# A change to a kernel

A Trainium2 kernel in raw Bass. Each change is traced through the code before it is run; then its result is given, and at the end why.

## The inputs

From the reference program:

~~~python
D_MODEL = 1024
BATCH = 1
SEQ = 512
DEPTH = 2
N_MIXERS = 2
CONV_CHANNELS = D_MODEL
CONV_WIDTH = 31
HEAD_DIM = 64
HEADS_PER_GROUP = 4
DILATION_PAIRS = ((128, 1), (512, 4), (2048, 16))
N_GROUPS = len(DILATION_PAIRS)
N_HEADS = N_GROUPS * HEADS_PER_GROUP
D_ATTN = N_HEADS * HEAD_DIM
N_BUCKETS = 32
REL_MAX_DISTANCE = 2048
D_FF = -(-8 * D_MODEL // (3 * 256)) * 256
EPS = 1e-6
N_CONV_LAYERS = (DEPTH + 1) // 2
N_ATTN_LAYERS = DEPTH // 2
NEG_INF = -1e30
DEPTH_2 = 1
RET_HEADS = 8
DSA_HEADS = 8
RET_WIDTH = RET_HEADS * HEAD_DIM
DSA_WIDTH = DSA_HEADS * HEAD_DIM
MIX_WIDTH = RET_WIDTH + DSA_WIDTH
IDX_HEADS = 8
IDX_DIM = 64
TOPK_MAX = 256
RET_CHUNK = 128
Q_BLOCK = 128
D_FF_2 = 2816
CONV_WIDTH_2 = 3
ROPE_THETA = 10000.0
IN_SIZES = (RET_WIDTH, RET_WIDTH, RET_WIDTH, RET_WIDTH,
            DSA_WIDTH, HEAD_DIM, HEAD_DIM,
            IDX_HEADS * IDX_DIM, IDX_DIM, IDX_HEADS)
_drawn_inputs = setup_inputs
def setup_inputs(seed=0):
    out = dict(first_inputs(seed))
    for name, value in second_inputs(seed + 1).items():
        if name != "x":
            out[name + "_2"] = value
    return out
def setup_inputs(seed=0):
    import zlib
    import numpy as np
    out = dict(_drawn_inputs(seed))
    spreads = {}
    factors = {'conv_b_pw1': 2.685,
     'conv_ln_b': 3.103,
     'mix_norm_post_2': 3.507,
     'ffn_norm_pre_2': 3.483,
     'ffn_norm_post_2': 5.084,
     'conv_b_2': 7.058}
    for name, (base, spread) in spreads.items():
        noise = np.random.default_rng([zlib.crc32(name.encode()), seed]).standard_normal(out[name].shape)
        drawn = base * np.exp(spread * noise) if base else spread * noise
        out[name] = __import__('jax').numpy.asarray(drawn.astype(out[name].dtype))
    for name, factor in factors.items():
        out[name] = (out[name] * factor).astype(out[name].dtype)
    return out
~~~

## The kernel

This version passes the check below. Parts that the changes do not touch are left out, as marked.

~~~python
import concourse.bass as bass
from concourse import mybir
from concourse.alu_op_type import AluOpType as ALU
from contextlib import ExitStack
F32 = mybir.dt.float32
F32R = mybir.dt.float32r
ACT = mybir.ActivationFunctionType
AX = mybir.AxisListType
P = 128
SEQ = 512
D_MODEL = 1024
DT = D_MODEL // P
CONV_WIDTH = 31
FF_TILES = 22
FF_HALF = FF_TILES // 2
# ... lines 16 to 25 left out
VECS = [("norm_mix0", 8), ("norm_mix1", 8), ("norm_ffn0", 8), ("norm_ffn1", 8), ("final", 8),
        ("b_pw1", 16), ("w_dw", CONV_WIDTH * 8), ("b_dw", 8), ("ln_g", 8), ("ln_b", 8), ("b_pw2", 8),
        ("mix_pre", 8), ("mix_post", 8), ("ffn_pre", 8), ("ffn_post", 8), ("conv3_w", 3 * 44), ("conv3_b", 44), ("masks", 8)]
# ... lines 29 to 39 left out
HD = 64
GROUP_HEADS = 4
BUCKETS = 32
NEG = -1e30
# ... lines 44 to 59 stand in the diff
        if 2 * t < GROUP_HEADS:
            jobs.append((t, [(0, 0, 128, [0]), (1, 128, 256, [0, 1])]))
            jobs.append((t, [(2, 0, 256, [1, 2]), (3, 256, 256, [2, 3])]))
        else:
# ... lines 64 to 80 left out
INP_KINDS = ["kv", "iq", "iq", "aq", "aq", "rk", "rq", "rv", "rk", "rq", "rv", "rg", "rg"]
INP_BANKS = [(2, 3), (0, 1), (6, 7)] + [(0, 1)] * 9 + [(0, 3)]
ROPE_UNITS = [j for j, k in enumerate(INP_KINDS) if k in ("iq", "rq", "rk", "aq")]
RAW_UNITS = [0] + ROPE_UNITS
SLOTS = 16
STAT_AT = SLOTS + 5
KV_AT = 2 * SLOTS + 4
# ... lines 88 to 98 left out
        self.name, self.n, self.kt, self.base = name, n, kt, base
# ... lines 100 to 102 left out
    def v(self, mult=1, add=0):
# ... lines 104 to 127 left out
def build(nc, a, out):
    layers, base = {}, 0
# ... lines 130 to 140 left out
    with ctx:
# ... lines 142 to 151 left out
        X = sb("X", [P, DT, SEQ])
# ... lines 153 to 163 left out
        R = sb("R", [P, SEQ])
        STD = sb("STD", [P, SEQ])
        ss_at = top[0]
        SSUM = sb("SSUM", [P, SEQ])
        SQ = sb("SQ", [P, 2, SEQ])
# ... lines 169 to 171 left out
        T_hid = sb("T_hid", [P, SEQ])
        FG = sb("FG", [P, DT])
# ... lines 174 to 179 left out
        PADDED = SEQ + CONV_WIDTH - 1 + 2
        U = sb("U", [P, DT, PADDED], at=arena)
        CV = sb("CV", [P, DT, SEQ], at=arena + 2 * FF_HALF * SEQ * 4)
# ... lines 183 to 199 left out
        onehot = sb("onehot", [BUCKETS + 1, 3, DIAG], at=h_at)
        table = sb("table", [BUCKETS + 1, 12], at=h_at + 4608)
        fvec = sb("fvec", [GROUP_HEADS, 3, DIAG], at=h_at + 8192)
        Y = sb("Y", [P, DT, SEQ], at=arena + 45056)
        GP = sb("GP", [P, 2, SEQ + 2], at=arena + 61440)
        AQ = sb("AQ", [P, 4, SEQ], at=arena)
        RQK = sb("RQK", [P, 8, SEQ], at=arena + 8192)
        RVT = sb("RVT", [P, 4, SEQ], at=arena + 24576)
        IQ = sb("IQ", [P, 4, SEQ], at=arena + 32768)
        OA = sb("OA", [P, 4, SEQ], at=arena + 32768)
        E2 = sb("E2", [P, 2, SEQ], at=arena + 40960)
        CS = sb("CS", [P, 2, SEQ], at=arena + 45056)
# ... lines 212 to 216 left out
        ISC = sb("ISC", [P, 3, SEQ], at=arena + 59392)
# ... lines 218 to 220 left out
        WK = sb("WK", [P, SEQ], at=arena + 65536)
# ... lines 222 to 225 left out
        NEGMAX = sb("NEGMAX", [P, 2, 2], at=arena + 69824)
        DEN = sb("DEN", [P, 2, 2], at=arena + 69856)
        RDEN = sb("RDEN", [P, 2, 2], at=arena + 69888)
# ... lines 229 to 235 stand in the diff
        D_lo = [sb(f"D_lo{i}", [P, CHUNK, P], F32R, at=w_at + 11264 * (3 + i) + 8192) for i in range(3)]
        tap_hi = sb("tap_hi", [P, CONV_WIDTH * DT], F32R, at=arena + 68352)
        tap_lo = sb("tap_lo", [P, CONV_WIDTH * DT], F32R, at=arena + 69344)
        T4 = [T_g, T_u, T_act, T_hid]
        LN_SQ = [SQ[:, 0, :], SQ[:, 1, :], T_u[:], T_act[:]]
        FIRST_SQ = [SSUM[:], SQ[:, 0, :], SQ[:, 1, :], T_g[:], T_u[:], T_act[:], T_hid[:], R[:]]
        bias_scratch = nc.dram_tensor("bias_scratch", (P, 12, DIAG), F32, kind="Internal").ap()
        bias_rows = nc.dram_tensor("bias_rows", (12, DIAG), F32, kind="Internal").ap()
        PS = [ctx.enter_context(nc.psum_tensor(f"PS{i}", [P, SEQ], F32)) for i in range(8)]
        AUX = PS[4:8]
        def vec(name, j, n=1):
            o = vec_at[name]
            if isinstance(j, At):
                return vecs[:, bass.ds(j.v(1, o), 1)]
            return vecs[:, o + j:o + j + 1]
        ident, ones, swap, dup, dupswap, headsum = (cmat[:, i, :] for i in range(6))
# ... lines 252 to 276 left out
        def sem(name):
            return ctx.enter_context(nc.semaphore(name))
        x_in = [sem(f"x_in{i}") for i in range(4)]
        vec_in = sem("vec_in")
# ... lines 281 to 289 left out
        acc_ready = sem("acc_ready")
        acc_free = sem("acc_free")
# ... lines 292 to 295 left out
        ss_made = sem("ss_made")
        stat_ready = sem("stat_ready")
        std_made = sem("std_made")
# ... lines 299 to 306 stand in the diff
        gate_in = sem("gate_in")
        gate_act = sem("gate_act")
        hid_made = sem("hid_made")
        hid_hi_made = sem("hid_hi_made")
        hid_lo_made = sem("hid_lo_made")
        pads_set = sem("pads_set")
        glu_made = sem("glu_made")
        conv_step = sem("conv_step")
        conv_made = sem("conv_made")
        ln_sum = sem("ln_sum")
# ... lines 317 to 419 left out
        conv_pe = sem("conv_pe")
        conv_pe_taken = sem("conv_pe_taken")
# ... lines 422 to 429 left out
        def _(sp):
# ... lines 431 to 445 left out
            def swap_halves(j):
                r = ROPE_UNITS.index(j)
                for i in range(2):
# ... lines 449 to 451 left out
                    src = T4[2 * (j % 2) + i]
# ... lines 453 to 513 left out
        def _(pe):
            def after(made, base):
                return lambda k: (made, base + k + 1)
            def product(b, kt, half, k, x_hi, x_lo, bank=None, first=0, last=None):
                dst = PS[2 * b + half if bank is None else bank]
# ... lines 519 to 549 left out
            def rms_sum(n):
# ... lines 551 to 553 left out
                nc.tensor.matmul(AUX[0][:], ones, SSUM[:], start=True, stop=True).then_inc(stat_ready, 1)
            def token_sum(n):
                pe.wait_ge(std_made, n)
                for part in range(3):
# ... lines 558 to 561 left out
                    src = (SSUM, SQ[:, 0, :], SQ[:, 1, :])[part]
# ... lines 563 to 566 left out
            def first_sum():
                pe.wait_ge(ss_made, SS_ADDS[MIX0])
                for b in range(4):
                    last = nc.tensor.matmul(AUX[0][:, b:b + 1], tokens(SSUM, b), ones[:, 0:1], start=(b == 0), stop=(b == 3))
                last.then_inc(stat_ready, 1)
            def token_spread(bank, made):
                for b in range(4):
                    last = nc.tensor.matmul(tokens(bank, b), R4[:, b:b + 1].to_broadcast([P, P]), ident, start=True, stop=True)
                last.then_inc(made, 1)
            def linear(name, x_hi=H_hi, x_lo=H_lo, ready=None, norm=None, beside_last=None):
                L = layers[name]
                def step(j):
                    first = j.i is None and j.c == 0
                    last = j.i is None and j.c == L.n - 1
                    unit(L, j, x_hi, x_lo, ready if first else None, None, beside_last if last else None)
# ... lines 582 to 585 left out
            def bias_products():
                pe.wait_ge(tab_in, 32)
                pe.wait_ge(pads_set, 2)
                pe.wait_ge(const2_in, 16)
                pe.wait_ge(acc_free, layers["pw2"].base)
                for g in range(3):
                    nc.tensor.matmul(PS[1 + g][0:GROUP_HEADS, 0:DIAG], table[:, GROUP_HEADS * g:GROUP_HEADS * (g + 1)],
                                     onehot[:, g, :], start=True, stop=True).then_inc(fvec_ps, 1)
            def conv_tap(n):
                m, t = PE_TAPS[n]
                p = [x for x, _ in PE_TILES].index(m)
                c, x = n // CHUNK, n % CHUNK
                if n == 0:
                    pe.wait_ge(std_made, 1)
# ... lines 600 to 612 stand in the diff
                    pe.wait_ge(first_lo, 1)
                if k == DT // 2:
                    pe.wait_ge(w_lo, 1)
                pe.wait_ge(h_lo_made, k + 1)
                for half in range(2):
                    last = product(0, L.kt, half, k, H_hi, H_lo)
                    if k == L.kt - 1:
                        last.then_inc(acc_ready, 1)
            for j in range(1, L.n):
                pe.wait_ge(w_lo, j + 1)
                if j >= 2:
                    pe.wait_ge(acc_free, j - 1)
                for half in range(2):
                    for k in range(L.kt):
                        last = product(j % 2, L.kt, half, k, H_hi, H_lo)
                        if k == L.kt - 1:
                            last.then_inc(acc_ready, 1)
                        g = SLOTS * j + 8 * half + k
                        if g == SUM0_AT:
                            first_sum()
# ... lines 633 to 646 stand in the diff
                if m == LN_PAIR:
                    pe.wait_ge(xc_made, DT + 1)
                else:
                    pe.wait_ge(xc_sq, m + 1)
                nc.tensor.matmul(PS[1][:], ones, LN_SQ[m % 4], start=(n == 0), stop=(n == len(LN_SUMS) - 1)).then_inc(ln_var_ready, 1)
            linear("pw2", HID_hi, HID_lo, ready=after(ln_lo_made, 0))
            def three_units(L):
                pe.wait_ge(w_lo, L.base + 2)
                pe.wait_ge(acc_free, L.base)
                for k in range(L.kt + 1):
                    if k < L.kt:
                        pe.wait_ge(h_lo_made, H_BASE[FFN_PRE] + k + 1)
                        for half in range(2):
                            last = product(L.base % 2, L.kt, half, k, H_hi, H_lo)
                            if k == L.kt - 1:
                                last.then_inc(acc_ready, 1)
                    if k:
                        last = product(1 - L.base % 2, L.kt, 0, k - 1, H_hi, H_lo)
                        if k == L.kt:
                            last.then_inc(acc_ready, 1)
                for k in range(L.kt):
                    last = product(1 - L.base % 2, L.kt, 1, k, H_hi, H_lo)
                    if k == L.kt - 1:
                        last.then_inc(acc_ready, 1)
                    if k == 3:
                        pe.wait_ge(ss_made, SS_BASE[FFN_PRE] + SS_ADDS[FFN_PRE])
                        pe.wait_ge(std_made, FFN_PRE)
                        for b in range(4):
                            tok = nc.tensor.matmul(AUX[0][:, b:b + 1], tokens(SSUM, b), ones[:, 0:1], start=(b == 0), stop=(b == 3))
                        tok.then_inc(stat_ready, 1)
                pe.wait_ge(w_lo, L.base + 3)
                for half in range(2):
                    for k in range(L.kt):
                        last = product(L.base % 2, L.kt, half, k, H_hi, H_lo, 6 + half)
                        if k == L.kt - 1:
                            last.then_inc(acc_ready, 1)
# ... lines 683 to 735 left out
            def dilated_values(n):
# ... lines 737 to 742 left out
                for x, (blk, c, key) in enumerate(ch):
                    first = x == 0 or ch[x - 1][0] != blk
                    end = x + 1 == len(ch) or ch[x + 1][0] != blk
# ... lines 746 to 867 left out
            def rv_transposes(n):
# ... lines 869 to 871 left out
                src = T4[(2 if n < 2 else 0) + n % 2]
# ... lines 873 to 982 left out
        def _(act):
# ... lines 984 to 992 left out
            def h_hi(n, gain, m):
# ... lines 994 to 997 left out
                dst = H_hi[:, bass.ds(m.v(), 1), :].rearrange("p o n -> p (o n)")
                src = X[:, bass.ds(m.v(), 1), :].rearrange("p o n -> p (o n)")
                scale = vec(gain, m) if gain is not None else FG[:, bass.ds(m.v(), 1)]
                nc.scalar.activation(dst, src, ACT.Copy, scale=scale).then_inc(h_hi_made, 1)
            def square(n, m, src=None):
                if src is None:
                    src = X[:, bass.ds(m.v(), 1), :].rearrange("p o n -> p (o n)")
# ... lines 1005 to 1012 left out
                dst = SSUM[:] if first else SQ[:, m.parity, :]
                nc.scalar.activation(dst, src, ACT.Square).then_inc(sq_made, 1)
                if n == FINAL:
                    dst = SSUM2[:] if first else SQ2[:, m.parity, :]
                    if m.i is not None or m.c >= 3:
                        act.wait_ge(ssum2, m.v(1, -2))
                    nc.scalar.activation(dst, src, ACT.Square, scale=vec("final", m)).then_inc(ssum2_sq, 1)
            def token_std(n):
                act.wait_ge(stat_ready, n + 1)
                nc.scalar.activation(STD4[:], AUX[0][:, 0:4], ACT.Sqrt, bias=epst[:], scale=1.0 / D_MODEL).then_inc(std_made, 1)
            def std(n):
                act.wait_ge(stat_ready, n + 1)
                nc.scalar.activation(STD[:], AUX[0][:], ACT.Sqrt, bias=epst[:], scale=1.0 / D_MODEL).then_inc(std_made, 1)
# ... lines 1026 to 1029 left out
            nc.scalar.activation(W_hi[0][:, 0:FIRST_COLS], W_raw[0][:, 0:FIRST_COLS], ACT.Copy).then_inc(w_half, 1)
            for m in range(0, DT, 2):
                if m == 2:
                    act.wait_ge(raw_in[0], 16)
                    nc.scalar.activation(W_hi[0][:, FIRST_COLS:2 * FIRST_COLS], W_raw[0][:, FIRST_COLS:2 * FIRST_COLS],
                                         ACT.Copy).then_inc(w_hi, 1)
# ... lines 1036 to 1042 left out
            first_square(DT - 2)
            first_square(DT - 1)
            act.wait_ge(vec_in, 16)
            act.dma_start(cmat[:, 2:9, :], a["cmat"][:, 2:9, :]).then_inc(const2_in, 16)
# ... lines 1047 to 1056 stand in the diff
                if p >= 2:
                    act.wait_ge(conv_pe, PE_ENDS[p - 2])
                n = SEQ + CONV_WIDTH - 1
                nc.scalar.activation(UP_hi[:, p % 2, 0:n], U[:, m, 0:n], ACT.Copy).then_inc(u_hi, 1)
            def diagonals(c):
                if c == 0:
                    act.wait_ge(w_parts, 2)
                if c >= 3:
                    act.wait_ge(conv_pe, CHUNK * (c - 2))
                for x, (m, t) in enumerate(PE_TAPS[CHUNK * c:CHUNK * (c + 1)]):
                    for dst, tap in ((D_hi, tap_hi), (D_lo, tap_lo)):
                        w = tap[:, t * DT + m:t * DT + m + 1].bitcast(F32)
                        last = nc.scalar.activation(dst[c % 3][:, x, :], ident, ACT.Copy, scale=w)
                last.then_inc(diag_made, 1)
            def glu_gate(j):
                act.wait_ge(gate_in, j + 1)
                nc.scalar.activation(T_act[:], T_g[:], ACT.Sigmoid, bias=vec("b_pw1", At(DT + j))).then_inc(gate_act, 1)
            def beside_pw1(g):
                j, s = divmod(g, SLOTS)
                if s == 0:
                    if j == 1:
                        token_std(MIX0)
                        warm_table(ACT.Sigmoid)
                        act.wait_ge(r_ps, TOKEN_NORMS.index(MIX0) + 1)
                        nc.scalar.activation(R[:], AUX[1][:], ACT.Copy).then_inc(r_copied, 1)
                        split_hi(act, L, At(0))
# ... lines 1083 to 1106 stand in the diff
            act.wait_ge(fvec_made, 3)
            act.dma_start(bias_rows.rearrange("(g h) d -> h g d", h=GROUP_HEADS), fvec[:]).then_inc(rows_out, 16)
            warm_table(ACT.Sqrt)
            for m in range(DT):
# ... lines 1111 to 1113 left out
                nc.scalar.activation(LN_SQ[m % 4], CV[:, m, :], ACT.Square).then_inc(xc_sq, 1)
            act.wait_ge(ln_var_ready, len(LN_SUMS))
            nc.scalar.activation(STD[:], PS[1][:], ACT.Sqrt, bias=epst[:], scale=1.0 / D_MODEL).then_inc(ln_std, 1)
            warm_table(ACT.Silu)
            for m in range(DT):
                act.wait_ge(ln_scaled, m + 1)
                nc.scalar.activation(CV[:, m, :], CV[:, m, :], ACT.Silu, bias=vec("ln_b", m), scale=vec("ln_g", m)).then_inc(ln_act, 1)
                act.wait_ge(ln_act, m + 1)
                nc.scalar.activation(HID_hi[:, m, :], CV[:, m, :], ACT.Copy).then_inc(ln_hi_made, 1)
# ... lines 1123 to 1165 left out
            def hid_hi(j, q0):
                act.wait_ge(hid_made, j.v(1, q0 + 1))
                dst = HID_hi[:, bass.ds(j.v(), 1), :].rearrange("p o n -> p (o n)")
# ... lines 1169 to 1175 left out
            def load_bias():
                act.wait_ge(scr_out, 16)
                t = bias_scratch.tensor
                def diagonals(h, rows, n):
                    return bass.AP(t, h * DIAG + rows - 1, [[12 * DIAG - 1, rows], [DIAG, GROUP_HEADS], [1, n]])
# ... lines 1181 to 1241 left out
            def raw_copy(j, half):
                i = RAW_UNITS.index(j)
                act.wait_ge(acc_ready, 2 * (L.base + j) + half + 1)
                if j == 0:
                    dst = A2[half]
                else:
                    dst = T4[2 * (j % 2) + half]
# ... lines 1249 to 1252 left out
                nc.scalar.activation(dst[:], PS[INP_BANKS[j][half]][:], ACT.Copy,
                                     scale=-HD ** -0.5 if INP_KINDS[j] == "aq" else 1.0).then_inc(raw_made, 1)
            def index_relu(p):
# ... lines 1256 to 1267 left out
                for n in (2 * p, 2 * p + 1):
                    h = n % 8
                    act.wait_ge(idx_rel, n + 1)
                    dst = buf[n % 4] if h else ISC[:, b - 1, 0:w]
                    nc.scalar.activation(dst, buf[n % 4], ACT.Copy, scale=IW[:, b, h:h + 1]).then_inc(idx_w, 1)
            def dsa_exp(n):
                w = P * (DSA_JOBS[n][0] + 1)
                act.wait_ge(a_nm, 2 * n + 2)
                for i in range(2):
                    if n:
                        act.wait_ge(a_pt_ps, 2 * n - 1 + i)
                    nc.scalar.activation(E2[:, i, 0:w], PS[2 + i][:, 0:w], ACT.Exp, scale=-1.0,
                                         bias=NEGMAX[:, n % 2, i:i + 1], accum_out=DEN[:, n % 2, i:i + 1]).then_inc(a_e, 1)
# ... lines 1281 to 1355 left out
            def mixed_hi(k):
                if k < 4:
                    act.wait_ge(gated, k + 1)
                    nc.scalar.activation(H_hi[:, k, :], RQK[:, k, :], ACT.Copy).then_inc(m_hi_made, 1)
                else:
                    act.wait_ge(acc_ready, 2 * (L.base + L.n))
                    act.wait_ge(oa_made, 16)
                    nc.scalar.activation(H_hi[:, k, :], OA[:, k - 4, :], ACT.Copy).then_inc(a_hi_made, 1)
# ... lines 1364 to 1376 left out
            def conv_gate_steps(name, j0, norm=None):
                L, q0 = layers[name], gu_base[name]
                def step(j):
                    if norm is None or j.i is not None or j.c != 1:
                        split_hi(act, L, j)
                    if j.i is None and j.c == 0 and norm is not None:
                        token_std(norm)
                        split_hi(act, L, At(1))
                        act.wait_ge(r_ps, TOKEN_NORMS.index(norm) + 1)
                        nc.scalar.activation(R[:], AUX[1][:], ACT.Copy).then_inc(r_copied, 1)
                    q = q0 - 44
                    for i, y in enumerate((T_g, T_u)):
                        act.wait_ge(g3_in, j.v(2, 2 * q + 1 + i))
                        nc.scalar.activation(y[:], GP[:, i, 2:SEQ + 2], ACT.Identity, scale=vec("conv3_w", j.plus(88 + 22 * i + j0)),
                                             bias=vec("conv3_b", j.plus(22 * i + j0))).then_inc(c3_y, 1)
# ... lines 1392 to 1396 left out
            add_steps("dn2a")
            conv_gate_steps("gu2b", 11)
            y_squares("dn2b", FFN_POST)
# ... lines 1400 to 1406 stand in the diff
                if m >= DT - POOL_LAST:
                    act.wait_ge(x_pool, m - DT + POOL_LAST + 1)
                else:
# ... lines 1410 to 1412 left out
        def _(pool):
            nc.gpsimd.memset(epst[:], EPS).then_inc(eps_set, 1)
            nc.gpsimd.memset(eps2t[:], EPS * EPS).then_inc(eps_set, 1)
            nc.gpsimd.memset(U[:, :, 0:CONV_WIDTH - 1], 0.0).then_inc(pads_set, 1)
            pool.wait_ge(pads_set, 1)
            def add_square(n, m):
# ... lines 1419 to 1423 left out
                nc.gpsimd.tensor_tensor(SSUM[:], SSUM[:], SQ[:, m.parity, :], ALU.add).then_inc(ss_made, 1)
                if n == FINAL:
                    pool.wait_ge(ssum2_sq, m.v(1, 1))
                    if m.i is not None or m.c >= 2:
                        pool.wait_ge(ssum2, m.v(1, -1))
# ... lines 1429 to 1447 stand in the diff
            add_squares(FFN0)
            add_squares(MIX1)
            pool.wait_ge(std_made, MIX1 + 1)
            nc.gpsimd.memset(B2[:], NEG).then_inc(pads_set, 1)
# ... lines 1452 to 1454 left out
            def rope(j):
                r = ROPE_UNITS.index(j)
                dst = {"iq": IQ, "rq": RQK, "rk": RQK, "aq": AQ}[INP_KINDS[j]]
# ... lines 1458 to 1460 left out
                for i in range(2):
# ... lines 1462 to 1465 left out
                    nc.gpsimd.tensor_tensor(dst[:, m0 + i, :], dst[:, m0 + i, :], TS[i][:], ALU.add).then_inc(rope_made, 1)
            def kv_rotated():
                pool.wait_ge(cr_made, 2)
                for i, dst in enumerate((KK, II)):
                    pool.wait_ge(kv_in[i], 96)
                    nc.gpsimd.tensor_tensor(dst[:], dst[:], CS[:, 0, :], ALU.mult).then_inc(kv_rot, 1)
                    nc.gpsimd.tensor_tensor(TSK[:, i, :], TSK[:, i, :], CS[:, 1, :], ALU.mult).then_inc(kv_rot, 1)
                    pool.wait_ge(kv_rot, 2 * i + 2)
                    nc.gpsimd.tensor_tensor(dst[:], dst[:], TSK[:, i, :], ALU.add).then_inc(kv_made, 1)
            def index_sum(b):
                w = P * (b + 1)
                buf = (SQ[:, 0, 0:w], SQ[:, 1, 0:w], DEC[:, 0, 0:w], DEC[:, 1, 0:w])
                for h in range(1, 8):
# ... lines 1479 to 1481 left out
                    nc.gpsimd.tensor_tensor(ISC[:, b - 1, 0:w], ISC[:, b - 1, 0:w], buf[n % 4], ALU.add).then_inc(isc_made, 1)
# ... lines 1483 to 1493 left out
                add_square(FFN_PRE, At(m))
            nc.gpsimd.memset(GP[:, :, 0:2], 0.0).then_inc(pads_set, 1)
            add_squares(FFN_POST)
# ... lines 1497 to 1505 stand in the diff
            dve.wait_ge(gain_in, 16)
            def h_lo(n, gain, m):
                dve.wait_ge(h_hi_made, m.v(1, H_BASE[n] + 1))
                dst = H_lo[:, bass.ds(m.v(), 1), :].rearrange("p o n -> p (o n)")
                hi = H_hi[:, bass.ds(m.v(), 1), :].rearrange("p o n -> p (o n)").bitcast(F32)
                src = X[:, bass.ds(m.v(), 1), :].rearrange("p o n -> p (o n)")
                scale = vec(gain, m) if gain is not None else FG[:, bass.ds(m.v(), 1)]
                nc.vector.scalar_tensor_tensor(out=dst, in0=src, scalar=scale, in1=hi, op0=ALU.mult,
                                               op1=ALU.subtract).then_inc(h_lo_made, 1)
            def rms(n):
                dve.wait_ge(std_made, n + 1)
                nc.vector.reciprocal(R[:], STD[:]).then_inc(r_made, 1)
                dve.wait_ge(r_made, n + 1)
            def split_lo(L, j):
                u = j.plus(L.base + 2)
# ... lines 1521 to 1532 left out
            def first_add(m):
# ... lines 1534 to 1536 left out
                nc.vector.tensor_tensor(SSUM[:], SSUM[:], FIRST_SQ[m], ALU.add).then_inc(ss_made, 1)
# ... lines 1538 to 1547 left out
            first_add(5)
            lo_of(At(1), kts[1])
            first_add(6)
            first_add(7)
# ... lines 1552 to 1591 stand in the diff
                n = SEQ + CONV_WIDTH - 1
                nc.vector.tensor_tensor(UP_lo[:, p % 2, 0:n], U[:, m, 0:n], UP_hi[:, p % 2, 0:n].bitcast(F32),
                                        ALU.subtract).then_inc(u_lo, 1)
            dve.wait_ge(w_parts, 1)
            nc.vector.tensor_tensor(tap_lo[:], vecs[:, vec_at["w_dw"]:vec_at["w_dw"] + CONV_WIDTH * DT],
# ... lines 1597 to 1599 left out
            dve.wait_ge(pads_set, 1)
            for j in range(L.n):
                u = At(L.base + j)
                if j == 0:
                    dve.wait_ge(std_made, MIX0 + 1)
                    nc.vector.reciprocal(R4[:], STD4[:]).then_inc(r_made, 1)
                    dve.wait_ge(r_copied, COPIED_NORMS.index(MIX0) + 1)
                dve.wait_ge(acc_ready, u.v(2, 2))
# ... lines 1608 to 1610 left out
                nc.vector.tensor_tensor(T_g[:], PS[2 * b + 1][:], R[:], ALU.mult).then_inc(gate_in, 1)
                if j:
                    dve.wait_ge(glu_made, j)
                nc.vector.tensor_tensor(T_u[:], PS[2 * b][:], R[:], ALU.mult).then_inc(acc_free, 1)
                dve.wait_ge(gate_act, j + 1)
                dve.wait_ge(acc_free, j + 1)
                nc.vector.scalar_tensor_tensor(out=U[:, j, HALO:HALO + SEQ], in0=T_u[:], scalar=vec("b_pw1", j),
                                               in1=T_act[:], op0=ALU.add, op1=ALU.mult).then_inc(glu_made, 1)
                if j < L.n - 1:
                    if j:
# ... lines 1621 to 1638 stand in the diff
                                               op0=ALU.mult, op1=ALU.add).then_inc(xc_made, 1)
            dve.wait_ge(xc_sq, LN_PAIR + 2)
            nc.vector.tensor_tensor(LN_SQ[LN_PAIR % 4], LN_SQ[LN_PAIR % 4], LN_SQ[LN_PAIR % 4 + 1], ALU.add).then_inc(xc_made, 1)
            split_lo(L, At(L.n - 1))
            dve.wait_ge(ln_std, 1)
            nc.vector.reciprocal(T_g[:], STD[:]).then_inc(ln_r, 1)
            dve.wait_ge(ln_r, 1)
            def ln_scale(m):
                nc.vector.tensor_tensor(CV[:, m, :], CV[:, m, :], T_g[:], ALU.mult).then_inc(ln_scaled, 1)
            for m in range(3):
                ln_scale(m)
            for m in range(DT):
# ... lines 1651 to 1653 left out
                nc.vector.tensor_tensor(HID_lo[:, m, :], CV[:, m, :], HID_hi[:, m, :].bitcast(F32),
                                        ALU.subtract).then_inc(ln_lo_made, 1)
            def add_steps(name, x0, norm=None, gain=None, bias=None):
                L = layers[name]
                def step(j):
                    u = j.plus(L.base)
                    b = u.parity
                    for half in range(2):
                        m = At(2 * j.c + half, None if j.i is None else j.i * 2)
                        dve.wait_ge(acc_ready, u.v(2, half + 1))
                        x = X[:, bass.ds(m.v(), 1), :].rearrange("p o n -> p (o n)")
                        if bias is None:
                            i = nc.vector.tensor_tensor(x, x, PS[2 * b + half][:], ALU.add)
                        else:
                            i = nc.vector.scalar_tensor_tensor(out=x, in0=PS[2 * b + half][:], scalar=vec(bias, m),
# ... lines 1669 to 1674 left out
                    nc.vector.sem_inc(acc_free, 1)
# ... lines 1676 to 1720 left out
            def logits(n):
# ... lines 1722 to 1728 left out
                for i in range(2):
# ... lines 1730 to 1736 left out
                    else:
                        w = SEQ // nb
                        bias = (B0, B1, B2)[g][:, h % GROUP_HEADS:h % GROUP_HEADS + 1, :].to_broadcast([P, nb, w])
# ... lines 1740 to 1843 left out
            def taken(j, half):
                dve.wait_ge(acc_ready, 2 * (L.base + j) + half + 1)
                kind, bank = INP_KINDS[j], PS[INP_BANKS[j][half]]
                if kind == "kv":
                    dve.wait_ge(kv_in[half], 96)
                    dst, scale = A2[half][:], R
                elif j in ROPE_UNITS:
                    dve.wait_ge(raw_made, 2 * RAW_UNITS.index(j) + half + 1)
                    m = 4 * (kind == "rk") + 2 * (kind in INP_KINDS[:j]) + half
                    dst, scale = {"iq": IQ, "rq": RQK, "rk": RQK, "aq": AQ}[kind][:, m, :], CS[:, 0, :]
                else:
# ... lines 1855 to 1858 left out
                    dst, scale = T4[2 * (j % 2) + half][:], R
# ... lines 1860 to 1893 left out
            def index_mask(b):
                dve.wait_ge(isc_made, 7 * b)
                dst = ISC[:, b - 1, b * P:(b + 1) * P]
                nc.vector.scalar_tensor_tensor(out=dst, in0=later, scalar=-3.0e38, in1=dst, op0=ALU.mult,
                                               op1=ALU.add).then_inc(isc_mask, 1)
            def choose(n):
                b, i = 1 + n // 16, n % 16
                w = P * (b + 1)
                src = ISC[:, b - 1, 0:w] if i == 0 else WK[:, 0:w]
# ... lines 1903 to 1981 left out
            def mixed_lo(k):
                if k < 4:
                    dve.wait_ge(m_hi_made, k + 1)
                    src, made = RQK[:, k, :], m_lo_made
                else:
                    dve.wait_ge(a_hi_made, k - 3)
                    src, made = OA[:, k - 4, :], a_lo_made
# ... lines 1989 to 2168 left out
    at = {"q": 0, "k": 768, "v": 1536}
# ... lines 2170 to 2204 left out
~~~

## The check

Each version is built for the chip and then run in the instruction-level simulator with its race detector on. The run must end, and the outputs must be finite and agree with the reference within bounds. A version can fail by a data race, a semaphore race, a deadlock, NaN or inf, wrong values, a read of memory that it has not written, or a refusal by the build. The simulator fills memory that was never written with NaN and refuses most reads of bytes that still belong to an earlier tile.

## Change 1, to the kernel above

~~~diff
--- before.py
+++ after.py
@@ -44,16 +44,23 @@
 DIAG = 384
 TOPK = 128
 RET_HEADS = 8
-PE_TILES = [(1, 0), (3, 0), (5, 6), (7, 10)]
+PE_TILES = [(1, 0), (5, 22), (7, 5)]
 PE_TAPS = [(m, t) for m, t0 in PE_TILES for t in range(t0, CONV_WIDTH)]
 PE_ENDS = [n + 1 for n, (m, t) in enumerate(PE_TAPS) if t == CONV_WIDTH - 1]
-DVE_TILES = [(0, 31), (2, 31), (4, 31), (5, 6), (6, 31), (7, 10)]
-DVE_TAPS = [5, 8, 21, 24, 24, 24, 24]
+DVE_TILES = [0, 3, 4, 6]
+DVE_TAPS = [5, 8, 9, 16, 16, 16, 16]
+POOL_TILES = [(2, CONV_WIDTH), (5, 22), (7, 5)]
+POOL_TAPS = [(m, t) for m, end in POOL_TILES for t in range(end)]
+POOL_ENDS = [n + 1 for n, (m, t) in enumerate(POOL_TAPS) if (m, t + 1) in POOL_TILES]
+SCALED = [n for n, (m, t) in enumerate(POOL_TAPS) if t]
 CHUNK = 6
 CHUNKS = (len(PE_TAPS) + CHUNK - 1) // CHUNK
-FIRST_TAP = 48
-CHUNK_AT = {g: c for c, g in enumerate([33, 36, 39] + [FIRST_TAP + CHUNK * (c - 2) for c in range(3, CHUNKS)])}
-TAKE_AT = {FIRST_TAP + PE_ENDS[i] + 1: i for i in range(2)}
+FIRST_TAP, TAPS_INSIDE = 64, 32
+CHUNK_AT = {g: c for c, g in enumerate([40, 46, 52] + [FIRST_TAP + 2 * CHUNK * (c - 2) for c in range(3, 8)])}
+TAKE_AT = FIRST_TAP + 2 * PE_ENDS[0] + 1
+SCALED_AT = [50 + 3 * k // 2 for k in range(30)] + [101 + 3 * k // 2 for k in range(18)]
+MEAN_POOL = [0, 2, 3, 1, 4]
+MADE = [0, 3, 4, 5, 6, 7]
 def dilated_jobs():
     jobs = []
     for t in range(6):
@@ -229,7 +236,7 @@
         A2 = [sb(f"A2{i}", [P, SEQ], at=w_at + 11264 * i + 8192) for i in range(2)]
         RF = sb("RF", [P, SEQ], at=w_at + 11264 * 4 + 8192)
         TS = [sb(f"TS{i}", [P, SEQ], at=w_at + 11264 * (2 + i) + 8192) for i in range(2)]
-        CVacc = T_hid
+        TAP = [SQ[:, 0, :], SQ[:, 1, :], STD[:], T_hid[:]]
         UP_hi = sb("UP_hi", [P, 2, PADDED], F32R, at=arena + 17408)
         UP_lo = sb("UP_lo", [P, 2, PADDED], F32R, at=arena + 21760)
         D_hi = [sb(f"D_hi{i}", [P, CHUNK, P], F32R, at=w_at + 11264 * i + 8192) for i in range(3)]
@@ -299,8 +306,8 @@
         r_made = sem("r_made")
         r_ps = sem("r_ps")
         r_copied = sem("r_copied")
-        y_scaled = sem("y_scaled")
-        t_pool = sem("t_pool")
+        act_scaled = sem("act_scaled")
+        pool_tap = sem("pool_tap")
         x_pool = sem("x_pool")
         warmed = sem("warmed")
         w_half = sem("w_half")
@@ -600,13 +607,15 @@
                 if n in (0, *PE_ENDS):
                     pe.wait_ge(u_lo, p + 1)
                     pe.wait_ge(r_copied, COPIED_NORMS.index(MIX0) + 1)
+                    if p == 2:
+                        pe.wait_ge(conv_pe_taken, 1)
                 if x == 0:
                     pe.wait_ge(diag_made, c + 1)
                 d_hi, d_lo = D_hi[c % 3][:, x, :], D_lo[c % 3][:, x, :]
                 x_hi, x_lo = UP_hi[:, p % 2, t:t + SEQ], UP_lo[:, p % 2, t:t + SEQ]
-                nc.tensor.matmul(AUX[p][:], d_hi, x_hi, start=n in (0, *PE_ENDS), stop=False)
-                nc.tensor.matmul(AUX[p][:], d_hi, x_lo, start=False, stop=False)
-                nc.tensor.matmul(AUX[p][:], d_lo, x_hi, start=False, stop=t == CONV_WIDTH - 1).then_inc(conv_pe, 1)
+                nc.tensor.matmul(AUX[p % 2][:], d_hi, x_hi, start=n in (0, *PE_ENDS), stop=False)
+                nc.tensor.matmul(AUX[p % 2][:], d_hi, x_lo, start=False, stop=False)
+                nc.tensor.matmul(AUX[p % 2][:], d_lo, x_hi, start=False, stop=t == CONV_WIDTH - 1).then_inc(conv_pe, 1)
             L = layers["pw1"]
             for k in range(L.kt):
                 if k == 0:
@@ -633,14 +642,20 @@
                         if g == SPREAD0_AT:
                             pe.wait_ge(r_made, MIX0 + 1)
                             token_spread(AUX[1], r_ps)
-                        if g >= FIRST_TAP:
-                            conv_tap(g - FIRST_TAP)
-            for n in range(SLOTS * L.n - FIRST_TAP, len(PE_TAPS)):
+                        if g >= FIRST_TAP and g % 2 == 0:
+                            conv_tap((g - FIRST_TAP) // 2)
+            for n in range(TAPS_INSIDE, len(PE_TAPS)):
                 conv_tap(n)
-            bias_products()
-            pe.wait_ge(ln_sum, 7)
+                if n == 55:
+                    bias_products()
+            pe.wait_ge(acc_free, L.n)
+            pe.wait_ge(ln_sum, len(MEAN_POOL) - 1)
             nc.tensor.matmul(PS[0][:], ones, SSUM[:], start=True, stop=False)
-            pe.wait_ge(conv_made, 6)
+            pe.wait_ge(conv_made, MADE.index(5) + 1)
+            nc.tensor.matmul(PS[0][:], ones, CV[:, 5, :], start=False, stop=False)
+            pe.wait_ge(conv_made, MADE.index(6) + 1)
+            nc.tensor.matmul(PS[0][:], ones, CV[:, 6, :], start=False, stop=False)
+            pe.wait_ge(conv_made, MADE.index(7) + 1)
             nc.tensor.matmul(PS[0][:], ones, CV[:, 7, :], start=False, stop=True).then_inc(ln_sum_ready, 1)
             pe.wait_ge(fvec_made, 3)
             for n, m in enumerate(LN_SUMS):
@@ -1047,10 +1062,19 @@
             nc.scalar.activation(tap_hi[:], vecs[:, vec_at["w_dw"]:vec_at["w_dw"] + CONV_WIDTH * DT], ACT.Copy).then_inc(w_parts, 1)
             L = layers["pw1"]
             act.wait_ge(eps_set, 2)
-            def take_conv(p):
-                act.wait_ge(conv_pe, PE_ENDS[p])
-                m = PE_TILES[p][0]
-                nc.scalar.activation(CV[:, m, :], AUX[p][:], ACT.Identity, bias=vec("b_dw", m)).then_inc(conv_pe_taken, 1)
+            def take_conv():
+                act.wait_ge(conv_pe, PE_ENDS[0])
+                m = PE_TILES[0][0]
+                nc.scalar.activation(CV[:, m, :], AUX[0][:], ACT.Identity, bias=vec("b_dw", m)).then_inc(conv_pe_taken, 1)
+            def scaled_tap(k):
+                n = SCALED[k]
+                m, t = POOL_TAPS[n]
+                if t == 1:
+                    act.wait_ge(glu_made, m + 1)
+                if k >= len(TAP):
+                    act.wait_ge(pool_tap, SCALED[k - len(TAP)] + 1)
+                nc.scalar.activation(TAP[k % len(TAP)], U[:, m, t:t + SEQ], ACT.Copy,
+                                     scale=vec("w_dw", t * DT + m)).then_inc(act_scaled, 1)
             def conv_hi(p):
                 m = PE_TILES[p][0]
                 act.wait_ge(glu_made, m + 1)
@@ -1083,24 +1107,30 @@
                     glu_gate(j - 1)
                     if j > 1:
                         split_hi(act, L, At(j - 1))
-                    if j - 1 in (1, 3, 5):
-                        conv_hi((j - 2) // 2)
+                    if j - 1 in (1, 5):
+                        conv_hi((j - 1) // 4)
                 if g in CHUNK_AT:
                     diagonals(CHUNK_AT[g])
-                if g in TAKE_AT:
-                    take_conv(TAKE_AT[g])
+                if g == TAKE_AT:
+                    take_conv()
+                if g in SCALED_AT:
+                    scaled_tap(SCALED_AT.index(g))
             def take_bias(g):
                 act.wait_ge(fvec_ps, g + 1)
                 nc.scalar.activation(fvec[:, g, :], PS[1 + g][0:GROUP_HEADS, 0:DIAG], ACT.Copy).then_inc(fvec_made, 1)
             for g in range(SLOTS, SLOTS * L.n):
                 beside_pw1(g)
             glu_gate(L.n - 1)
-            conv_hi(3)
+            conv_hi(2)
             act.dma_start(onehot[:], a["onehot"]).then_inc(tab_in, 16)
             act.dma_start(table[0:BUCKETS, :], a["rel_bias"]).then_inc(tab_in, 16)
-            for g, c in CHUNK_AT.items():
-                if g >= SLOTS * L.n:
-                    diagonals(c)
+            for k in range(len(SCALED_AT), len(SCALED) - 4):
+                scaled_tap(k)
+            diagonals(8)
+            for k in range(len(SCALED) - 4, len(SCALED)):
+                scaled_tap(k)
+            diagonals(9)
+            diagonals(10)
             split_hi(act, L, At(L.n - 1))
             for g in range(3):
                 take_bias(g)
@@ -1400,7 +1430,7 @@
             token_std(FFN_POST)
             for m in range(DT - POOL_LAST, DT):
                 act.wait_ge(sq_made, 8 * FFN_POST + m + 1)
-                nc.scalar.activation(Y[:, m, :], Y[:, m, :], ACT.Copy, scale=vec("ffn_post", m)).then_inc(y_scaled, 1)
+                nc.scalar.activation(Y[:, m, :], Y[:, m, :], ACT.Copy, scale=vec("ffn_post", m)).then_inc(act_scaled, 1)
             act.wait_ge(r_ps, len(TOKEN_NORMS) + 1)
             nc.scalar.activation(R[:], AUX[2][:], ACT.Copy).then_inc(r_copied, 1)
             for m in (1, 5, 3, 7):
@@ -1429,19 +1459,41 @@
                     nc.gpsimd.tensor_tensor(SSUM2[:], SSUM2[:], SQ2[:, m.parity, :], ALU.add).then_inc(ssum2, 1)
             L = layers["pw1"]
             pool.wait_ge(stat_ready, 1)
-            for n, (m, made, count) in enumerate([(0, conv_made, 1), (1, conv_pe_taken, 1), (2, conv_made, 2), (3, conv_pe_taken, 2),
-                                                  (4, conv_made, 3), (6, conv_made, 4), (5, conv_made, 5)]):
-                if m == 6:
-                    pool.wait_ge(ln_sum, n)
-                    pool.wait_ge(acc_ready, 2 * (L.base + L.n))
-                    nc.gpsimd.memset(table[BUCKETS:BUCKETS + 1, :], NEG).then_inc(pads_set, 1)
-                    pool.wait_ge(pads_set, 2)
-                pool.wait_ge(made, count)
-                if n == 0:
-                    nc.gpsimd.tensor_copy(SSUM[:], CV[:, m, :]).then_inc(ln_sum, 1)
+            def taps(x):
+                m, end = POOL_TILES[x]
+                for n in range(POOL_ENDS[x] - end, POOL_ENDS[x]):
+                    t = POOL_TAPS[n][1]
+                    if t == 0:
+                        pool.wait_ge(vec_in, 16)
+                        pool.wait_ge(glu_made, m + 1)
+                        nc.gpsimd.tensor_scalar(CV[:, m, :], U[:, m, 0:SEQ], vec("w_dw", m), vec("b_dw", m),
+                                                ALU.mult, ALU.add).then_inc(pool_tap, 1)
+                        continue
+                    k = SCALED.index(n)
+                    pool.wait_ge(act_scaled, k + 1)
+                    pool.wait_ge(pool_tap, n)
+                    nc.gpsimd.tensor_tensor(CV[:, m, :], CV[:, m, :], TAP[k % len(TAP)], ALU.add).then_inc(pool_tap, 1)
+            def mean_add(i):
+                m = MEAN_POOL[i]
+                if m == 1:
+                    pool.wait_ge(conv_pe_taken, 1)
                 else:
-                    pool.wait_ge(ln_sum, n)
-                    nc.gpsimd.tensor_tensor(SSUM[:], SSUM[:], CV[:, m, :], ALU.add).then_inc(ln_sum, 1)
+                    pool.wait_ge(conv_made, MADE.index(m) + 1)
+                pool.wait_ge(ln_sum, i - 1)
+                nc.gpsimd.tensor_tensor(SSUM[:], SSUM[:], CV[:, m, :], ALU.add).then_inc(ln_sum, 1)
+            taps(0)
+            pool.wait_ge(conv_made, 1)
+            pool.wait_ge(pool_tap, POOL_ENDS[0])
+            nc.gpsimd.tensor_tensor(SSUM[:], CV[:, 0, :], CV[:, 2, :], ALU.add).then_inc(ln_sum, 1)
+            mean_add(2)
+            taps(1)
+            mean_add(3)
+            mean_add(4)
+            pool.wait_ge(ln_sum, len(MEAN_POOL) - 1)
+            pool.wait_ge(acc_ready, 2 * (L.base + L.n))
+            nc.gpsimd.memset(table[BUCKETS:BUCKETS + 1, :], NEG).then_inc(pads_set, 1)
+            pool.wait_ge(pads_set, 2)
+            taps(2)
             def add_squares(norm):
                 for m in range(DT):
                     add_square(norm, At(m))
@@ -1497,9 +1549,9 @@
             pool.wait_ge(r_copied, COPIED_NORMS.index(FFN_POST) + 1)
             for n in range(POOL_LAST):
                 m = DT - POOL_LAST + n
-                pool.wait_ge(y_scaled, n + 1)
-                nc.gpsimd.tensor_tensor(Y[:, m, :], Y[:, m, :], R[:], ALU.mult).then_inc(t_pool, 1)
-                pool.wait_ge(t_pool, n + 1)
+                pool.wait_ge(act_scaled, len(SCALED) + n + 1)
+                nc.gpsimd.tensor_tensor(Y[:, m, :], Y[:, m, :], R[:], ALU.mult).then_inc(pool_tap, 1)
+                pool.wait_ge(pool_tap, len(POOL_TAPS) + n + 1)
                 nc.gpsimd.tensor_tensor(X[:, m, :], X[:, m, :], Y[:, m, :], ALU.add).then_inc(x_pool, 1)
         @block.vector
         def _(dve):
@@ -1552,40 +1604,35 @@
             dve.wait_ge(vec_in, 16)
             L = layers["pw1"]
             HALO = CONV_WIDTH - 1
-            todo = [(m, t) for m, end in DVE_TILES for t in range(end)]
+            todo = [(m, t) for m in DVE_TILES for t in range(CONV_WIDTH)]
             taken_steps = [0]
             def conv(count, upto):
                 while count and todo and todo[0][0] < upto:
                     m, t = todo.pop(0)
-                    dst = (CV[:, m, :], CVacc[:])[t % 2]
+                    acc = AUX[2 + t % 2][:]
                     w = vec("w_dw", t * DT + m)
                     src = U[:, m, t:t + SEQ]
                     if t >= 2:
                         dve.wait_ge(conv_step, taken_steps[0] - 1)
                     if t == 0:
-                        i = nc.vector.tensor_scalar(dst, src, w, vec("b_dw", m), ALU.mult, ALU.add)
+                        i = nc.vector.tensor_scalar(acc, src, w, vec("b_dw", m), ALU.mult, ALU.add)
                     elif t == 1:
-                        i = nc.vector.tensor_scalar(dst, src, w, None, ALU.mult)
+                        i = nc.vector.tensor_scalar(acc, src, w, None, ALU.mult)
                     else:
-                        i = nc.vector.scalar_tensor_tensor(out=dst, in0=src, scalar=w, in1=dst, op0=ALU.mult, op1=ALU.add)
+                        dst = CV[:, m, :] if t == CONV_WIDTH - 1 else acc
+                        i = nc.vector.scalar_tensor_tensor(out=dst, in0=src, scalar=w, in1=acc, op0=ALU.mult, op1=ALU.add)
                     i.then_inc(conv_step, 1)
                     taken_steps[0] += 1
                     count -= 1
-                    if (m, t + 1) in DVE_TILES:
+                    if t == CONV_WIDTH - 1:
                         dve.wait_ge(conv_step, taken_steps[0])
-                        i = nc.vector.tensor_tensor(CV[:, m, :], CV[:, m, :], CVacc[:], ALU.add)
-                        if t == CONV_WIDTH - 1:
-                            i.then_inc(conv_made, 1)
-                            dve.wait_ge(conv_made, (0, 2, 4, 6).index(m) + 1)
-                        else:
-                            i.then_inc(conv_step, 1)
-                            taken_steps[0] += 1
-                            dve.wait_ge(conv_step, taken_steps[0])
-            def conv_joined(p):
+                        nc.vector.tensor_tensor(CV[:, m, :], CV[:, m, :], AUX[3][:], ALU.add).then_inc(conv_made, 1)
+                        dve.wait_ge(conv_made, MADE.index(m) + 1)
+            def conv_join(p):
                 m = PE_TILES[p][0]
                 dve.wait_ge(conv_pe, PE_ENDS[p])
-                nc.vector.tensor_tensor(CV[:, m, :], CV[:, m, :], AUX[p][:], ALU.add).then_inc(conv_made, 1)
-                dve.wait_ge(conv_made, 3 + p)
+                dve.wait_ge(pool_tap, POOL_ENDS[p])
+                nc.vector.tensor_tensor(CV[:, m, :], CV[:, m, :], AUX[p % 2][:], ALU.add).then_inc(conv_made, 1)
             def conv_lo(p):
                 m = PE_TILES[p][0]
                 dve.wait_ge(u_hi, p + 1)
@@ -1621,18 +1668,18 @@
                         dve.wait_ge(glu_made, j + 1)
                         conv(4, j + 1)
                     split_lo(L, At(j))
-                    if j in (1, 3, 5):
-                        conv_lo(j // 2)
+                    if j in (1, 5):
+                        conv_lo(j // 4)
                     if j == 0:
                         dve.wait_ge(glu_made, 1)
                     conv(DVE_TAPS[j] - (4 if j else 0), j + 1)
             dve.wait_ge(glu_made, L.n)
             conv(1, DT)
-            conv_lo(3)
-            conv(9, DT)
-            conv_joined(2)
+            conv_lo(2)
+            conv(20, DT)
+            conv_join(1)
             conv(len(todo), DT)
-            conv_joined(3)
+            conv_join(2)
             dve.wait_ge(ln_sum_ready, 1)
             for m in range(DT):
                 nc.vector.scalar_tensor_tensor(out=CV[:, m, :], in0=PS[0][:], scalar=-1.0 / D_MODEL, in1=CV[:, m, :],
~~~

### Trace

1. Hunks in order.
- Constants: PE tiles (1,0),(5,22),(7,5); DVE tiles 0,3,4,6; Pool tiles 2, 5, 7; new schedules.
- `CVacc` becomes `TAP` = SQ0, SQ1, STD, T_hid.
- `y_scaled`, `t_pool` become `act_scaled`, `pool_tap`.
- PE `conv_tap`: bank `AUX[p % 2]`, wait `conv_pe_taken` at p=2.
- PE loop: a tap on even g; `bias_products` at n=55; mean into PS[0] in four matmuls.
- ACT: single `take_conv`, new `scaled_tap`.
- ACT schedule and tail, `diagonals` 8 to 10.
- FFN_POST increments renamed.
- Pool: `taps`, `mean_add`, moved `table` memset.
- Pool FFN_POST waits offset.
- DVE `conv` accumulates in AUX[2], AUX[3]; `conv_join`.
- DVE schedule.

2. Counts. PE_TAPS = 31+9+26 = 66, PE_ENDS = [31,40,66], CHUNKS = 11. L.n = 8, since the old chunks sit at g up to 127 and DVE_TAPS has 7 entries. Inside taps: g = 64..126 even, n = 0..31, matching TAPS_INSIDE = 32. POOL_TAPS = 31+22+5 = 58, POOL_ENDS = [31,53,58], SCALED = 30+21+4 = 55. SCALED_AT has 48 distinct entries, 50..93 and 101..126. The tail does k = 48..50 (rest of tile 5) and 51..54 (tile 7). CHUNK_AT = 40,46,52,76,88,100,112,124, then 8, 9, 10 in the tail. TAKE_AT = 127. Every tap of all eight tiles is covered exactly once.

3. DVE taps. The todo list holds 124. Running totals by j: 5, 13, 22, then j=3 adds 16 (38, tile 3 allowed as 3<4), 54, j=5 70 (tile 4), j=6 86. Then 87, 107, `conv_join(1)`, 124, `conv_join(2)`. Tile 4 ends at 93, before the join. `conv_made` order: 0,3,4,5,6,7, equal to MADE.

4. DVE in PSUM. Outputs are fp32, and each instruction has at most one PSUM tensor input (`in1=acc`), which the Trainium skill, "PSUM — Partial Sum Buffer", allows. Tap t waits `conv_step >= taken-1`, so tap t-2 on the same bank is complete. At t=30 the result goes to CV from AUX[2]; the add of AUX[3] waits for all steps. The next tile's t=0 and t=1 come after `dve.wait_ge(conv_made, MADE.index(m) + 1)`. `conv_join` no longer waits on itself, but its increment completes in DVE's FIFO before tile 6's, and the centring waits `ln_sum_ready`. PE no longer writes banks 6, 7 in this phase. Later PE use in `three_units` follows pw2, which waits `ln_lo_made`, a later DVE product.

5. PE banks. Does p=0 overwrite AUX[0] while `token_std` reads it? `pe.wait_ge(std_made, 1)` at n=0 closes that. p=1 in AUX[1] follows the `r_copied` wait. p=2 reuses AUX[0] after `conv_pe_taken >= 1`. AUX[1] is read by `conv_join(1)` after `conv_pe >= 40` and PE does not touch it again here. `bias_products` writes PS[1..3] after `acc_free >= layers["pw2"].base`. PS[0] gets the new `pe.wait_ge(acc_free, L.n)`; one group, `start=True` first only.

6. TAP buffers, first writes. STD: MIX0 uses STD4, so STD is free. T_hid replaced CVacc's use. SQ0, SQ1 are FIRST_SQ[1], [2], read by DVE `first_add`; ACT writes at k=0 after `glu_made >= 3`, a later DVE increment. Reuse: k=4 waits `pool_tap >= SCALED[0]+1 = 2`, which is tap n=1 done. k=30 (n=32) waits SCALED[26]+1 = 28. Correct. Pool reads after `act_scaled >= k+1` and chains CV by `pool_tap >= n`.

7. TAP buffers, last reads. Is SQ0 rewritten as `LN_SQ[0]` while Pool still reads k=52? The ACT loop's waits at lines 1111 to 1113 are left out. The printed `xc_made` producer follows `ln_sum_ready`, which follows `conv_made >= 6`, which follows `pool_tap >= 58`; squaring centred CV needs that wait. STD is rewritten after `ln_var_ready`, later still.

8. Deadlock inside pw1. ACT g=50 needs `glu_made >= 3`; `glu_gate(2)` runs at g=48 or in that unit's early step (line left out; the `if s == 0` branch is printed). DVE j=2 needs PE unit 2 and ACT steps at g ≤ 48. Pool `taps(0)` needs only ACT. k=30 at g=101 needs `glu_made >= 6`, after `glu_gate(5)` at j=6. k=34 (g=107) needs `pool_tap >= 33`, so Pool must pass `conv_made >= 1` and `mean_add(2)` with `conv_made >= 2`. Tile 3 ends at DVE tap 62, within `conv(12, 6)` of j=5 (58 to 70), after `conv_lo(1)`, which needs `conv_hi(1)` at g=96. That precedes g=107. `diagonals(c)` waits `conv_pe >= 6(c-2)`: c=7 at g=124 needs 30 taps, PE g=122, inside unit 7. Unit 7 needs `acc_free >= 6` and `w_lo >= 8`; their producers are ACT steps at g ≤ 96 and DVE j ≤ 5, and PE needs chunks 0..5, made by g=100. `diagonals(5)` needs tap 17 (PE g=98, unit 6), fed by `split_hi(At(4))` at g=80. No cycle.

9. Deadlock in the tail. `glu_gate(6)` at g=112 needs DVE j=6, which follows j=5 and needs PE unit 6 and `glu_gate(5)` at g=96. `take_conv` at 127 needs tap 30 (chunk 5). Tap 31 needs `u_lo >= 2`, present. `conv_hi(2)` waits `conv_pe >= 31` and `glu_made >= 8`. k=48..50 need Pool inside `taps(1)`. `diagonals(8)` needs 36 taps, chunks ≤ 5. k=51..54 need `pool_tap` 50..53, all in `taps(1)`. `diagonals(9)` needs 42 taps: n=40 needs `u_lo >= 3`, from `conv_lo(2)` after `conv_hi(2)`. `diagonals(10)` needs 48, before n=55. `bias_products` needs `pads_set >= 2`: Pool's `mean_add(4)` needs `conv_made >= 3`, DVE tap 93, independent of PE. `conv_join(2)` needs 66 taps and Pool `taps(2)`; both reachable.

10. Mean sum. `ln_sum`: first add 1, `mean_add(2)` waits 1, (3) waits 2, (4) waits 3, total 4 = `len(MEAN_POOL) - 1`. Tiles 0,2,3,1,4 in SSUM, plus 5,6,7 on PE. SSUM's first write follows `stat_ready >= 1`. CV[2] is read after `pool_tap >= 31`.

11. `onehot`, `table` lie at `h_at`. ACT's DMAs follow `glu_gate(7)` as before, and the memset keeps its `acc_ready` wait. CV starts at arena+45056; U spans 8×544×4 = 17408 bytes, so there is no overlap.

12. FFN_POST counts. `act_scaled` stands at 55 and `pool_tap` at 58, matching the offsets. Each has one incrementing engine.

13. Legality on Pool. `tensor_scalar` with two fp32 pointer scalars and `tensor_tensor` use SBUF only, all 128 partitions from partition 0, so each core stays on its own partitions. `vec_in` is waited. U's pad was set by Pool and waited; ACT's read of the pad is ordered through DVE's `pads_set` wait and `glu_made`.

14. Weighing. Counts agree, no cycle appears, and each reuse has a wait. The riskiest new access is the rewrite of SQ0/SQ1 between ACT and Pool, closed by `act.wait_ge(pool_tap, SCALED[k - len(TAP)] + 1)`; next is AUX[0] at p=2, closed by `conv_pe_taken`. The forecast is a pass, with residual risk in omitted lines.

Verdict before the run: it passes the check (chance of passing: 72 in 100).

### Result

The version passed the check. It also gave the right result on a Trainium2 chip.

## Why change 1 passed

A near version failed with a data race:

~~~text
RaceCondition: Serialization hazard (Pool instruction with Q7 core 2 writing SBUF partitions 32-47 then Pool instruction with Q7 core 0 writing SBUF partitions 32-47): the earlier instruction is Pool instruction #65 and engine Pool is only synchronized with Pool instructions through #64 when the current instruction issues; two Q7 cores both reading, or both writing, the same 16 SBUF partitions at the same time can corrupt data and hang the Pool engine (seen on trn2 hardware). Make the Pool engine wait for the earlier instruction's completion before it issues the current one.
Earlier instruction:
[cut]
~~~

From that version to this one:

~~~diff
--- before.py
+++ after.py
@@ -1490,4 +1490,5 @@
             mean_add(3)
             mean_add(4)
+            pool.wait_ge(ln_sum, len(MEAN_POOL) - 1)
             pool.wait_ge(acc_ready, 2 * (L.base + L.n))
             nc.gpsimd.memset(table[BUCKETS:BUCKETS + 1, :], NEG).then_inc(pads_set, 1)
~~~

The riskiest place was the moved `nc.gpsimd.memset(table[BUCKETS:BUCKETS + 1, :], NEG)`. `BUCKETS` is 32, so it writes one row at partition 32. The message states the rule: two Q7 cores writing the same 16 partitions at once can corrupt data and hang Pool. Here core 2 wrote partitions 32-47 in the earlier instruction and core 0 writes them in the current one.

The printed message names no source line. The pair is likely the `SSUM` add of `mean_add(4)` followed by this memset. The add covers 128 partitions, and "synchronized ... through #64" fits its own wait `ln_sum >= 3`, which covers only the previous add. The tensors differ, so no data dependency asks for a wait.

`pool.wait_ge(ln_sum, len(MEAN_POOL) - 1)` waits for 4, the increment of that last add, so the memset issues after it completes. The old code had the same guard, `pool.wait_ge(ln_sum, n)`. `pool.wait_ge(pads_set, 2)` guards the other side, before `taps(2)`.

The Trainium skill, "GPSIMD Engine Reference", says consecutive Pool instructions are no barrier between cores. The version without the wait failed in the simulator; no chip run of it is shown.

The trace in hindsight. The outcome was reached without the deciding risk: no step names the Q7 hazard at the memset. Step 11 cites only its `acc_ready` wait, which the failing version also has. Step 13's "each core stays on its own partitions" leaves out the one-row memset. Step 14 therefore ranks SQ0/SQ1 first.

Step 9 is false in "independent of PE": DVE tap 93 falls in `conv(20, DT)`, after `conv_lo(2)`, which waits for `conv_hi(2)` and so for `conv_pe >= 31`. PE passes tap 30 before `bias_products` at n=55, so no cycle results. Step 8's "needs only ACT" leaves out that `taps(0)` also waits for `glu_made >= 3`, which DVE increments; ACT's k=0 waits for the same count.

Step 2's reason "the old chunks sit at g up to 127" is false: the old `CHUNK_AT` has 18 chunks and reaches 48 + 6 × 15 = 138. The seven entries of `DVE_TAPS` do support L.n = 8. The other counts in step 2 and those in steps 3, 10 and 12 hold.

Step 7 rested on left-out lines, and L.n = 8 was inferred; the passing run agrees with both. The line that step 8 calls left out, `glu_gate(j - 1)`, stands in the diff under `if s == 0`, so `glu_gate(2)` runs at g=48.

To carry over. When a Pool instruction whose operand is a few partitions starting above 0, such as this one-row memset at partition 32, is moved or added, check that Pool waits on the completion semaphore of the preceding Pool instruction and on this one's before the next, even when the tensors differ.
